# A change to a kernel

A Trainium2 kernel in raw Bass. Each change is traced through the code before it is run; then its result is given, and at the end why.

## The inputs

From the reference program:

~~~python
D_MODEL = 1024
BATCH = 1
SEQ = 256
DEPTH = 2
N_A_LAYERS = (DEPTH + 1) // 2
N_B_LAYERS = DEPTH // 2
DIFF_HEAD_DIM = 64
DIFF_V_DIM = 2 * DIFF_HEAD_DIM
DIFF_HEADS = D_MODEL // DIFF_V_DIM
MOBA_HEAD_DIM = 64
MOBA_HEADS = D_MODEL // MOBA_HEAD_DIM
MOBA_BLOCK = 256
MOBA_TOPK = 3
D_FF = 4 * D_MODEL
REL_BUCKETS = 32
REL_MAX_DIST = 128
REL_HEADS = 2 * DIFF_HEADS
Q_BLOCK = 128
DEEPNORM_ALPHA = (2 * DEPTH) ** 0.25
DEEPNORM_BETA = (8 * DEPTH) ** -0.25
LN_EPS = 1e-5
DEPTH_2 = 1
RET_HEADS = 4
RET_DK = 256
RET_DV = 256
RET_CHUNK = 128
MLA_HEADS = 8
MLA_NOPE = 128
MLA_ROPE = 64
MLA_V = 128
MLA_Q_LORA = 384
MLA_KV_LORA = 256
ATTN_BLOCK = 128
ROPE_THETA = 10000.0
N_GROUPS = 4
EXPERTS_PER_GROUP = 8
TOP_K = 2
D_EXPERT = 256
EPS = 1e-6
RET_QK_W = RET_HEADS * RET_DK
RET_V_W = RET_HEADS * RET_DV
MLA_V_W = MLA_HEADS * MLA_V
SPLITS = [RET_QK_W, RET_QK_W, RET_V_W, RET_V_W, MLA_Q_LORA, MLA_KV_LORA, MLA_ROPE, D_MODEL, D_MODEL]
IN_W = sum(SPLITS)
def setup_inputs(seed=0):
    out = dict(first_inputs(seed))
    for name, value in second_inputs(seed + 1).items():
        if name != "x":
            out[name + "_2"] = value
    return out
def setup_inputs(seed=0):
    import zlib
    import numpy as np
    out = dict(_drawn_inputs(seed))
    spreads = {}
    factors = {'lam_a': 8.0,
     'subln_a': 7.066,
     'b_ada_2': 2.784,
     'norm1_2': 6.261,
     'norm2_2': 4.839,
     'q_norm_2': 8.0,
     'kv_norm_2': 8.0,
     'b_grp_2': 6.046,
     'b_exp_2': 5.93,
     'final_norm_2': 2.834}
    for name, (base, spread) in spreads.items():
        noise = np.random.default_rng([zlib.crc32(name.encode()), seed]).standard_normal(out[name].shape)
        drawn = base * np.exp(spread * noise) if base else spread * noise
        out[name] = __import__('jax').numpy.asarray(drawn.astype(out[name].dtype))
    for name, factor in factors.items():
        out[name] = (out[name] * factor).astype(out[name].dtype)
    return out
~~~

## The kernel

This version passes the check below. Parts that the changes do not touch are left out, as marked.

~~~python
import math
from contextlib import ExitStack
import numpy as np
import concourse.bass as bass
from concourse import mybir
D = 1024
KT = D // 128
SEQ = 256
QT = SEQ // 128
D_FF = 4096
PAIRS = D_FF // 256
RING = 4
# ... lines 13 to 18 left out
EXPERTS = 32
SLOTS = 32
ROUNDS = SEQ // SLOTS
QUADS = EXPERTS // 4
CHUNKS = ROUNDS * QUADS
# ... lines 24 to 80 left out
def program(nc, A):
# ... lines 82 to 84 left out
    with ctx:
# ... lines 86 to 108 left out
        scr = sb("scr", [128, 2, 1536])
        mod = sb("mod", [128, 6144])
# ... lines 111 to 115 left out
        with nc.sbuf_tensor("chunk_tabs", [128, 8 + 72], i32) as chunk_tabs:
            tabs = chunk_tabs
# ... lines 118 to 163 left out
        o_mla = mod[:, 0:2048].rearrange("p (q n) -> p q n", q=2)
# ... lines 165 to 177 left out
        sel, gsel = (carve(0, QT, 128) for _ in range(2))
        hid_e = carve(0, 256)
        silu_e = carve(0, 256)
        turned = carve(0, 512)
        y_hi, y_lo = (x_lo[:, 4 * i:4 * i + 4, :].rearrange("p (a b) t -> p a (b t)", a=2) for i in range(2))
        place_t = hid_hi[:, 0, 0, :]
        w3_slots = [stage[:, :, :].rearrange("p a b -> p (a b)"), mod[:, 0:2048], big[:, 0:2048], big[:, 2048:4096]]
        w2_slots = [big[:, 4096:6144], v_tm[:, :, :].rearrange("p a b -> p (a b)"), mod[:, 2048:4096],
                    o_tm[:, :, :].rearrange("p a b -> p (a b)")]
        upto = carve(1, QUADS, QUADS)
        steps_of = carve(1, QUADS, ROUNDS)
# ... lines 189 to 191 left out
        shift_f = carve(1, 72)
        passed = q_t[:, 0:3, :].rearrange("p a b -> p (a b)")[:, 0:576].rearrange("p (i s) -> p i s", s=QUADS)
# ... lines 194 to 198 left out
        gates, picked, posn = (carve(1, QT, EXPERTS) for _ in range(3))
        w_rt = carve(1, KT, 36)
        now = sb("now", [128, 8])
        gate_now = sb("gate_now", [128, 8])
        slot_gate = sb("slot_gate", [128, 1])
        warm = sb("warm", [128, 1])
        squares = scr[:, 0, 0:1024]
        y_f = [k_t[:, 4 * half:4 * half + 4, 128:256] for half in range(2)]
# ... lines 207 to 220 left out
        pp = ctx.enter_context(nc.psum_tensor("pp", [128, 2, 512], f32))
        tp = ctx.enter_context(nc.psum_tensor("tp", [128, 2, 512], f32))
        ret_bank = [acc[:, i, :] for i in (0, 2, 1, 3)]
        up_bank, turn_bank, y_bank = pp[:, 0, :], pp[:, 1, :], (tp[:, 0, :], tp[:, 1, :])
# ... lines 225 to 229 left out
        S = {n: sem(n) for n in """
# ... lines 231 to 234 left out
            dve_chain act_chain pool_chain lam_ready lam_exp lam_done c_silu ada_step ada_done mod_mm mod_done modc_done
# ... lines 236 to 239 left out
            sel_ready gsel_ready xe_ready xe_done w1_full w1_moved w1_used w3_used w2_used w3_full w2_full silu_done hid_done turn_ready turned_done y0_ready y0_scaled y1_scaled y0_done y1_done y0_low y1_low
# ... lines 241 to 271 left out
        def _(sp):
# ... lines 273 to 286 left out
            for layer in range(2):
# ... lines 288 to 301 left out
                down = A["w_down"][layer, :, :]
                def up_cols(j):
                    load(b + max(2 * j - 1, 0), up[:, :, 256 * j:256 * j + 256])
                def down_rows(j):
                    load(b + min(2 * j + 2, 31), down[j * 256:(j + 1) * 256, :].rearrange("(k p) n -> p k n", p=128))
# ... lines 307 to 335 left out
            def load_w1(s, e):
                load_part(w1_slots[:, (4 if s else 0) + e, :], w1[4 * s + e, :, :, :], w1_here[e] if s else S["w1_full"])
            def load_w3(s, e):
                load_part(w3_slots[e], w3[4 * s + e, :, :, :], S["w3_full"])
            def load_w2(s, e):
                load_part(w2_slots[e], w2[4 * s + e, :, :, :], S["w2_full"])
# ... lines 342 to 373 left out
            for s in range(1, QUADS):
                done = sp.value_load(tabs[0:1, s - 1:s], min_val=1, max_val=CHUNKS)
                sp.wait_ge(S["w3_used"], done)
                for e in range(4):
                    load_w3(s, e)
                sp.wait_ge(S["w2_used"], done)
                for e in range(4):
                    load_w2(s, e)
                if s + 1 < QUADS:
                    sp.wait_ge(S["w1_moved"], 4 * s + 1)
# ... lines 384 to 392 left out
        def _(pool):
# ... lines 394 to 407 left out
            pool.dma_start(lam_rows, bass.AP(A["lam_a"].tensor, 0, [[0, 128], [1, 256]])).then_inc(S["lam_in"], 16)
            pool.wait_ge(S["bias_copied"], 1)
            pool.dma_start(A["bias_dram"], bias_rows.unsqueeze(1).to_broadcast([16, COPIES, 512]))\
# ... lines 411 to 413 left out
            link(pool.memset(mod[:, :], 0.0))
            pool.dma_start(mod[0:1, :], A["b_ada_2"]).then_inc(S["badd_in"], 16)
            pool.wait_ge(S["bias_dram"], 16)
            t = A["bias_dram"].tensor
            for a in range(GROUPS):
                src = bass.AP(t, 127 + (512 - RUN) * a, [[512 - 1, RUN], [COPIES * 512, 16], [1, 256]])
# ... lines 420 to 427 left out
            def rows(src_g, src_b, i):
                pool.dma_start(rows_g, bass.AP(src_g.tensor, i * 1024, [[0, 128], [1, 1024]]))\
                    .then_inc(S["rowsg_in"], 16)
                pool.dma_start(rows_b, bass.AP(src_b.tensor, i * 1024, [[0, 128], [1, 1024]]))\
# ... lines 432 to 448 left out
            pool.dma_start(rows_g, bass.AP(A["norm2_2"].tensor, 0, [[0, 128], [1, 1024]]))\
                .then_inc(S["rowsg_in"], 16)
            pool.dma_start(rows_b, bass.AP(A["final_norm_2"].tensor, 0, [[0, 128], [1, 1024]]))\
# ... lines 452 to 457 left out
            pool.memset(turned, 0.0).then_inc(S["turned_done"], 1)
            pool.wait_ge(S["turned_done"], 1)
            pool.wait_ge(S["half_used"], half_index(B_WO + 3, 1) + 1)
            link(pool.tensor_copy(place_t, turned[:, 0:256]))
            pool.memset(slot_gate[:, :], 0.0).then_inc(S["w1_moved"], 1)
            pool.tensor_copy(y_lo[:, 0, :], turned).then_inc(S["y0_low"], 1)
            pool.tensor_copy(y_lo[:, 1, :], turned).then_inc(S["y1_low"], 1)
            pool.wait_ge(S["trips_ready"], 1)
            for s in range(1, QUADS):
                done = pool.value_load(tabs[0:1, s - 1:s], min_val=1, max_val=CHUNKS)
                pool.wait_ge(w1_here[0], 16 * s)
                pool.wait_ge(S["w1_used"], done)
                for e in range(4):
                    if e:
                        pool.wait_ge(w1_here[e], 16 * s)
                    pool.tensor_copy(w1_slots[:, e, :], w1_slots[:, 4 + e, :]).then_inc(S["w1_moved"], 1)
        @block.tensor
        def _(pe):
# ... lines 476 to 554 left out
            def tile_first_out(b, turn, filler, cuts=(0, 512, 1024)):
# ... lines 556 to 562 left out
                base = inputs[0]
                inputs[0] += 4
                busy(filler)
                pe.wait_ge(S["x_split"], base + 1)
                for j in range(4):
# ... lines 568 to 570 left out
                    if j == 1:
                        turn()
                pe.wait_ge(S["x_split"], base + 3)
# ... lines 574 to 577 left out
                for i in range(1, 4):
                    if i == 2:
                        pe.wait_ge(S["x_split"], base + 4)
# ... lines 581 to 752 left out
            def mlp(layer):
                b = B_MLP[layer]
                base = inputs[0]
                inputs[0] += 4
                def before(j):
                    if j < 2:
                        pe.wait_ge(S["x_split"], base + 3 + j)
# ... lines 760 to 770 left out
                def down(v):
                    pe.wait_ge(S["hid_ready"], PAIRS * layer + v + 1)
                    for j in range(4):
                        if j % 2 == 0:
                            half_ready(b + 2 * v + 2, j // 2)
                        for q in range(QT):
                            last = down_part(v, j, q)
                        if j % 2 == 1:
                            last.then_inc(S["half_used"], 1)
                up(0)
                for v in range(PAIRS - 1):
# ... lines 782 to 784 left out
                    down(v)
# ... lines 786 to 813 left out
            for part in range(2):
                for j in range(8):
                    at = 1024 * part + 128 * j
                    last = pe.matmul(pp[:, 0, 8 * part + j:8 * part + j + 1], mod[:, at:at + 128],
                                     con("ones")[:, 0:1], start=True, stop=True)
            last.then_inc(S["mod_mm"], 1)
            def mod_rows(part):
                if part:
                    pe.wait_ge(S["mod_done"], 2 * part)
                for half in range(2):
                    at = 2048 + 1024 * part + 512 * half
                    pe.matmul(pp[:, half, :], con("ones"), mod[:, at:at + 512], start=True, stop=True)\
# ... lines 826 to 1015 left out
                    if kt % 4 == 0:
                        emptied(turned_at - 2 + kt // 4)
                    pe.matmul(pp[:, q, 0:36], q_t[:, kt, q * 128:(q + 1) * 128], w_rt[:, kt, :],
                              start=(kt == 0), stop=False)
                return pe.matmul(pp[:, q, 0:36], con("ones", 1), brow[0:1, 0:36], start=False, stop=True)
            def residual_in(q):
                for half in range(2):
                    pe.matmul(acc[:, 2 * q + half, :], ident, h_tm[:, q, 512 * half:512 * half + 512],
                              start=True, stop=False)
            for q in range(QT):
                last = logits(q, turn_rows(q))
            last.then_inc(S["lg_ready"], 1)
            residual_in(0)
            pe.wait_ge(S["mask_ready"], 1)
            pe.matmul(pp[:, 0, 0:32], con("tri"), picked[:, 0, :], start=True, stop=True)
            pe.matmul(pp[:, 0, 32:64], con("ones"), picked[:, 0, :], start=True, stop=False)
            pe.matmul(pp[:, 0, 32:64], con("tri"), picked[:, 1, :], start=False, stop=True)
            pe.matmul(pp[:, 0, 64:96], con("ones"), picked[:, 0, :], start=True, stop=False)
            pe.matmul(pp[:, 0, 64:96], con("ones"), picked[:, 1, :], start=False, stop=True).then_inc(S["pos_ready"], 1)
            def gather(half):
                for j in range(4):
                    f = slice(512 * half + 128 * j, 512 * half + 128 * j + 128)
                    for q in range(QT):
                        last = pe.matmul(y_bank[half][:, 128 * j:128 * j + 128], u_tm[:, q, f], sel[:, q, :],
                                         start=(q == 0), stop=(q == 1))
                last.then_inc(S["xe_ready"], 1)
            pe.wait_ge(S["u_done"], QT)
            pe.wait_ge(S["sel_ready"], 1)
            gather(0)
            gather(1)
            residual_in(1)
            pe.wait_ge(S["trips_ready"], 1)
            chunks = pe.value_load(tabs[0:1, 7:8], min_val=QUADS, max_val=CHUNKS)
            def combine(half, stop=False, tiles=range(QT)):
                for q in tiles:
                    for y in (y_hi, y_lo):
                        last = pe.matmul(acc[:, 2 * q + half, :], place_t[:, 128 * q:128 * q + 128], y[:, half, :],
                                         start=False, stop=stop and y is y_lo)
                return last
            def up(part, weight):
                for kt in range(KT):
                    for e in range(4):
                        last = pe.matmul(up_bank[32 * e:32 * e + 32, 256 * part:256 * part + 256],
# ... lines 1059 to 1090 stand in the diff
                                             turned[:, 128 * f + 32 * e:128 * f + 32 * e + 32],
# ... lines 1092 to 1097 stand in the diff
            for q in range(QT):
                combine(1, stop=True, tiles=[q]).then_inc(S["sums_ready"], 1)
        @block.scalar
        def _(act):
            groups = [0]
            def copied(dsts, scales=None, shifts=None):
                g = groups[0]
                groups[0] += 1
                act.wait_ge(S["tp_ready"], g + 1)
                off = 0
                for i, dst in enumerate(dsts):
                    n = dst.shape[1] if len(dst.shape) == 2 else dst.shape[1] * dst.shape[2]
                    src = tp[:, g % 2, off:off + n]
                    if len(dst.shape) == 3:
                        src = src.rearrange("p (a b) -> p a b", a=dst.shape[1])
                    if scales is None:
                        last = act.activation(dst, src, ACT.Copy)
                    elif shifts is None:
                        last = act.activation(dst, src, ACT.Identity, scale=scales[i])
                    else:
                        last = act.activation(dst, src, ACT.Identity, scale=scales[i], bias=shifts[i])
                    off += n
                last.then_inc(S["tp_done"], 1)
            def to_feature_major(dst, scale=None, shift=None, fast=True):
                for q in range(QT):
                    for half in range(2):
                        fs = range(4 * half, 4 * half + 4)
                        if scale is None:
                            copied([dst[:, 4 * half:4 * half + 4, q * 128:(q + 1) * 128]])
                        else:
                            copied([dst[:, f, q * 128:(q + 1) * 128] for f in fs], [scale(f) for f in fs],
                                   None if shift is None else [shift(f) for f in fs])
            inputs = [0]
            plain = [0]
            def to_input_plain(scale=None, parts=None, count=4, out=x_hi, order=halves_of_tiles()):
                at = plain[0] % 4
                for place in (order[at:at + count] if parts is None else map(quarter, parts)):
                    g = groups[0]
                    groups[0] += 1
                    assert g == PLAIN[plain[0]]
                    plain[0] += 1
                    act.wait_ge(S["tp_ready"], g + 1)
                    dst = out[(slice(None),) + place]
                    src = tp[:, g % 2, :].rearrange("p (a b) -> p a b", a=dst.shape[1])
                    if scale is None:
                        last = act.activation(dst, src, ACT.Copy)
# ... lines 1144 to 1155 left out
            def high_part(b, k):
# ... lines 1157 to 1162 left out
                act.activation(shaped(high_half(b, k), raw), raw, ACT.Copy).then_inc(S["hi_ready"], 1)
# ... lines 1164 to 1177 left out
            act.activation(bias_rows, pp[0:16, 0, :], ACT.Copy).then_inc(S["bias_copied"], 1)
# ... lines 1179 to 1188 left out
            def attention(layer):
                b = B_ATT[layer]
                high(b + 2, n=2)
                if layer == 0:
                    act.wait_ge(S["vec_mm"], 1)
                    act.activation(vec[:, :], pp[:, 1, 0:128], ACT.Copy).then_inc(S["vec_done"], 1)
                high(b + 4)
                used(b + 3)
                act.activation(v_tm[:, 0, :], acc[:, 0:2, :].rearrange("p a b -> p (a b)"), ACT.Copy)
                act.activation(v_tm[:, 1, :], acc[:, 2:4, :].rearrange("p a b -> p (a b)"), ACT.Copy)\
# ... lines 1199 to 1206 left out
                def queries(i):
                    used(b + 4 + 2 * i)
                    act.activation(q_t[:, 2 * i:2 * i + 2, :].rearrange("p a b -> p (a b)"), pp[:, 0, :], ACT.Copy)\
# ... lines 1210 to 1213 left out
                def out(c):
                    if layer == 0:
                        act.wait_ge(S["o_ready"], c + 1)
                        act.activation(o_tm[:, :, 128 * c:128 * c + 128], head_banks(c)[:, :, 384:512], ACT.Copy)\
# ... lines 1218 to 1278 left out
            def norm_input(i, gain, shift):
                def scaled(*halves):
                    to_input(lambda f: column(gain, 8 * (i // 2) + f), lambda f: column(shift, 8 * (i // 2) + f),
                             halves)
                norm_root(i, 0)
                if i == 1:
                    scaled(0, 1)
                    norm_root(i, 1)
                    high(B_ATT[1] + 1)
                    scaled(0, 1)
                    return
                scaled(0)
                norm_root(i, 1)
                scaled(1)
                scaled(0, 1)
# ... lines 1294 to 1313 left out
            def mod_rows(part):
                for half in range(2):
                    at = 2048 + 1024 * part + 512 * half
                    act.wait_ge(S["mod_mm"], 2 * part + half + 2)
                    act.activation(mod[:, at:at + 512], pp[:, half, :], ACT.Copy).then_inc(S["mod_done"], 1)
# ... lines 1319 to 1346 left out
            for q in range(QT):
                act.activation(lat[:, q, 0:384], acc[:, 2 * q, 0:384], ACT.Copy)
                act.activation(lat[:, q, 384:640], acc[:, 2 * q + 1, 0:256], ACT.Copy)
                for x in range(2):
                    last = act.activation(lat[:, q, 640 + 128 * x:768 + 128 * x].rearrange("p (r c) -> p r c", r=4),
                                          acc[:, 2 * q + 1, 256 + 32 * x:288 + 32 * x].unsqueeze(1)
                                          .to_broadcast([128, 4, 32]), ACT.Copy)
# ... lines 1354 to 1363 left out
            for pair in range(4):
                act.wait_ge(S["uq_ready"], pair + 1)
                act.activation(qn_t[:, 2 * pair:2 * pair + 2, :].rearrange("p a b -> p (a b)"), pp[:, pair % 2, :],
                               ACT.Copy).then_inc(S["uq_done"], 1)
            act.wait_ge(S["uq_done"], 6)
            for pair in range(4):
                act.wait_ge(S["uq_ready"], 6 + pair + 1)
                act.activation(kn_t[:, 2 * pair:2 * pair + 2, :].rearrange("p a b -> p (a b)"), pp[:, pair % 2, :],
                               ACT.Copy).then_inc(S["uq_done"], 1)
            high(rqk_block(3))
            act.wait_ge(S["ukv_used"], 1)
            banks_out(v_mla, ACT.Copy, S["vmla_done"])
# ... lines 1376 to 1391 left out
            def values_out(half):
                used(B_RV + 2 * half + 1)
                act.wait_ge(S["rk_done"], 4)
                half_out(half, v_tm, ACT.Copy, S["rv_done"])
# ... lines 1396 to 1399 left out
            for h in range(4):
                act.wait_ge(S["y_ready"], h + 1)
                act.activation(o_tm[:, :, 256 * h:256 * h + 256], ret_bank[h].rearrange("p (a b) -> p a b", a=2),
                               ACT.Copy).then_inc(S["y_done"], 1)
# ... lines 1404 to 1435 left out
            mod_rows(3)
            high(B_MO + 2, n=2)
            used(B_RO + 3)
            to_input_plain(count=2, out=late_pair[0], order=tiles_of_halves())
            high(B_WO, n=2)
            to_input_plain(count=2, out=late_pair[0], order=tiles_of_halves())
            high(B_WO + 2, n=2)
            def router_squares(q):
                act.wait_ge(S["res_ready"], q + 1)
                act.activation(squares, h_tm[:, q, :], ACT.Square, accum_out=sv[:, 6 + q:7 + q])\
                    .then_inc(S["sq2_done"], 1)
            def router_root(q):
                act.wait_ge(S["r_stat"], 2 + q + 1)
                act.activation(rstd[:, q:q + 1], sr[:, q:q + 1], ACT.Sqrt).then_inc(S["r_rstd"], 1)
            def router_rows(q):
                act.wait_ge(S["u_ready"], q + 1)
                act.activation(u_tm[:, q, :].rearrange("p (k j) -> p j k", k=KT),
                               o_tm[:, q, :].rearrange("p (j k) -> p j k", k=KT), ACT.Copy).then_inc(S["u_done"], 1)
            def router_turned(q):
                for half in range(2):
                    copied([q_t[:, 4 * half:4 * half + 4, q * 128:(q + 1) * 128]])
            act.activation(warm[:, :], rstd[:, 0:1], ACT.Sqrt)
            router_squares(0)
            router_root(0)
            router_turned(0)
            router_rows(0)
            router_squares(1)
            router_root(1)
            router_turned(1)
            router_rows(1)
            act.wait_ge(S["lg_max"], 1)
            for q in range(QT):
                last = act.activation(group_exp[:, q, :], lg_groups[:, q, :], ACT.Exp, bias=group_top[:, q:q + 1],
                                      accum_out=group_sum[:, q:q + 1])
            last.then_inc(S["lg_exp"], 1)
            act.wait_ge(S["lg_m2"], 1)
            act.activation(ratio, gap, ACT.Exp).then_inc(S["lg_e2"], 1)
            def take_gathered(half):
                act.activation(xe[:, 4 * half:4 * half + 4, 0:128], y_bank[half].rearrange("p (a b) -> p a b", a=4),
                               ACT.Copy).then_inc(S["xe_done"], 1)
            for half in range(2):
                act.wait_ge(S["xe_ready"], half + 1)
# ... lines 1478 to 1500 stand in the diff
                act.activation(rstd[:, q:q + 1], sr[:, q:q + 1], ACT.Sqrt).then_inc(S["r_rstd"], 1)
        @block.vector
        def _(dve):
            n = [0]
            def link(ins):
                n[0] += 1
                ins.then_inc(S["dve_chain"], 1)
                dve.wait_ge(S["dve_chain"], n[0])
            def column(name, i=0):
                at = VEC[name][0] + i
                return vec[:, at:at + 1]
            def used(b):
                dve.wait_ge(S["half_used"], half_index(b, 1) + 1)
            inputs = [0]
            input_groups = [g + i for g in SHIFTED_AT for i in range(4)]
            plain = [0]
            def split_plain(scale=None, parts=None, count=4, out=x_pair, order=halves_of_tiles()):
                at = plain[0] % 4
                for place in (order[at:at + count] if parts is None else map(quarter, parts)):
                    g = PLAIN[plain[0]]
                    plain[0] += 1
                    dve.wait_ge(S["xh_ready"], plain[0])
                    hi, lo = out[0][(slice(None),) + place], out[1][(slice(None),) + place]
                    src = tp[:, g % 2, :].rearrange("p (a b) -> p a b", a=hi.shape[1])
                    if scale is None:
                        last = dve.tensor_tensor(lo, src, hi, ALU.subtract)
                    else:
                        last = dve.scalar_tensor_tensor(lo, src, scale, hi, ALU.mult, ALU.subtract)
                    last.then_inc(S["tp_split"], 1)
            def split_part():
                n = inputs[0]
                g, (q, half) = input_groups[n], divmod(n % 4, 2)
                inputs[0] += 1
                dve.wait_ge(S["tp_done"], turns_done(g))
                at = slice(4 * half, 4 * half + 4), slice(q * 128, (q + 1) * 128)
                link(dve.tensor_copy(x_hi[:, at[0], at[1]], x_f[:, n % 2, :, :]))
                dve.tensor_tensor(x_lo[:, at[0], at[1]], x_f[:, n % 2, :, :], x_hi[:, at[0], at[1]],
                                  ALU.subtract).then_inc(S["x_split"], 1)
            def split_input(n=4):
                for _ in range(n):
                    split_part()
            def low_part(b, k):
# ... lines 1543 to 1547 left out
                dve.tensor_tensor(shaped(low_half(b, k), raw), raw, shaped(high_half(b, k), raw),
                                  ALU.subtract).then_inc(S["lo_ready"], 1)
# ... lines 1550 to 1553 left out
            def ada(start, end):
                for i in range(start, end):
# ... lines 1556 to 1562 left out
                    part = mod[:, j * 1024:(j + 1) * 1024]
# ... lines 1564 to 1570 left out
            def mixing():
                dve.wait_ge(S["lam_exp"], 1)
                link(dve.tensor_tensor(lam_s[:, 0:1], lam_s[:, 3:4], lam_s[:, 2:3], ALU.subtract))
# ... lines 1574 to 1587 left out
            def attention(layer):
# ... lines 1589 to 1652 left out
                def heads_scale(first, last, count):
                    if layer == 0:
                        dve.wait_ge(S["osq_rstd"], count)
                        for q in range(QT):
                            o3 = o_tm[:, q, 128 * first:128 * last].rearrange("p (h d) -> p h d", d=128)
                            r = head_rstd[:, q, first:last].unsqueeze(2).to_broadcast([128, last - first, 128])
# ... lines 1659 to 1737 left out
            def layer_norm(i, b):
                if i:
                    dve.wait_ge(S["h_done"], i)
                def normalise(q):
                    dve.wait_ge(S["ln_rstd"], QT * i + q + 1)
                    dve.tensor_scalar(o_tm[:, q, :], o_tm[:, q, :], mv[:, q, 0:1], rstd[:, q:q + 1],
                                      ALU.subtract, ALU.mult).then_inc(S["ln_out"], 1)
# ... lines 1745 to 1757 left out
            def mlp(layer):
                b = B_MLP[layer]
                def square(v):
# ... lines 1761 to 1770 left out
                    dve.tensor_tensor(hid_lo[:, v % 2, :, :].rearrange("p a b -> p (a b)"), h, hi,
                                      ALU.subtract).then_inc(S["hid_ready"], 1)
# ... lines 1773 to 1796 left out
            def last_norm(q):
                link(dve.scalar_tensor_tensor(o_tm[:, q, :], o_tm[:, q, :], mv[:, q, 0:1], rows_g,
                                              ALU.subtract, ALU.mult))
# ... lines 1800 to 1831 left out
            def rotate(out1, out2, bank, cos, sin, done, count, tmp):
# ... lines 1833 to 1835 left out
                dve.tensor_tensor(a, x, cos.unsqueeze(1).to_broadcast([128, 2, 256]), ALU.mult)
                link(dve.tensor_tensor(b, x, sin.unsqueeze(1).to_broadcast([128, 2, 256]), ALU.mult))
                dve.tensor_tensor(out1, a[:, 0, :], b[:, 1, :], ALU.subtract)
                dve.tensor_tensor(out2, a[:, 1, :], b[:, 0, :], ALU.add).then_inc(done, 1)
                dve.wait_ge(done, count)
            tmp = mod[:, 0:1024].rearrange("p (a b) -> p a b", a=2)
# ... lines 1842 to 1889 left out
            def first(c):
                banks = acc[:, 2 * (c % 2):2 * (c % 2) + 2, 0:384]
                soft_first(16 + c, c % 2, ((slice(0, 384), banks,
                                            con("mask").unsqueeze(1).to_broadcast([128, 2, 384])),), MLA_SCALE)
# ... lines 1894 to 1937 left out
            for q in range(QT):
                for h in range(4):
                    j = 4 * q + h
                    cols = slice(256 * h, 256 * h + 256)
                    last = dve.tensor_scalar(o_tm[:, q, cols], o_tm[:, q, cols], mv[:, j, 0:1], rstd[:, j:j + 1],
                                             ALU.subtract, ALU.mult)
# ... lines 1944 to 1982 left out
            link(dve.scalar_tensor_tensor(mod[:, 4096:5120], mod[:, 4096:5120], 1.0, rows_g, ALU.add, ALU.mult))
# ... lines 1984 to 1992 left out
            def residual(q):
                bank = acc[:, 2 * q:2 * q + 2, :].rearrange("p a b -> p (a b)")
                link(dve.tensor_tensor(o_tm[:, q, :], bank, mod[:, 2048:3072], ALU.mult))
                dve.tensor_tensor(h_tm[:, q, :], h_tm[:, q, :], o_tm[:, q, :], ALU.add).then_inc(S["res_ready"], 1)
            def residual_half(q, half):
                cols = slice(512 * half, 512 * half + 512)
                link(dve.tensor_tensor(o_tm[:, q, cols], acc[:, 2 * q + half, :],
                                       mod[:, 2048 + 512 * half:2560 + 512 * half], ALU.mult))
                return dve.tensor_tensor(h_tm[:, q, cols], h_tm[:, q, cols], o_tm[:, q, cols], ALU.add)
            def scale(q):
                dve.wait_ge(S["res_ready"], q + 1)
                link(dve.tensor_tensor(o_tm[:, q, :], h_tm[:, q, :], mod[:, 4096:5120], ALU.mult))
            def shift(q):
                dve.wait_ge(S["r_rstd"], 2 + q + 1)
                dve.scalar_tensor_tensor(o_tm[:, q, :], o_tm[:, q, :], rstd[:, q:q + 1], mod[:, 3072:4096],
# ... lines 2008 to 2016 left out
            quads, rounds = (con("iota")[:, 0:n] for n in (QUADS, ROUNDS))
            link(dve.tensor_scalar(limits, rounds, float(SLOTS), None, ALU.mult))
            link(dve.tensor_tensor(upto, quads.unsqueeze(2).to_broadcast([128, QUADS, QUADS]),
                                   quads.unsqueeze(1).to_broadcast([128, QUADS, QUADS]), ALU.is_ge))
# ... lines 2021 to 2033 left out
            def of_groups(t):
                return t.unsqueeze(2).to_broadcast([128, 8, 8])
            def of_tiles(t):
                return t.unsqueeze(2).to_broadcast([128, QT, 4])
            order8 = con("order").unsqueeze(1).to_broadcast([128, 8, 8])
            order4 = con("order")[:, 0:4].unsqueeze(1).to_broadcast([128, QT, 4])
# ... lines 2040 to 2052 left out
            dve.tensor_tensor(gap, best2, best1, ALU.subtract).then_inc(S["lg_m2"], 1)
# ... lines 2054 to 2062 left out
            dve.wait_ge(S["pos_ready"], 1)
            pos = pp[:, 0, 0:64].rearrange("p (q e) -> p q e", q=2)
            iota = con("iota")
            def by_slot(t):
                return t[:, :, :].rearrange("p q (e n) -> p (q e) n", e=4)
            def select():
                dve.tensor_tensor(by_slot(sel), iota[:, 1:SLOTS + 1].unsqueeze(1).to_broadcast([128, 8, SLOTS]),
                                  now[:, :].unsqueeze(2).to_broadcast([128, 8, SLOTS]), ALU.is_equal)\
                    .then_inc(S["sel_ready"], 1)
            def of_tile(t):
                return t[:, :].rearrange("p (q e) -> p q e", q=QT)
            link(dve.scalar_tensor_tensor(of_tile(now), pos[:, :, 0:4], 1.0, picked[:, :, 0:4], ALU.add, ALU.mult))
            select()
            dve.scalar_tensor_tensor(posn, pos, 1.0, picked, ALU.add, ALU.mult)
            totals = pp[:, 0, 64:96].rearrange("p (s e) -> p s e", e=4)
            link(dve.tensor_reduce(most, totals, AX.X, ALU.max))
            link(dve.scalar_tensor_tensor(steps_of, most.unsqueeze(2).to_broadcast([128, QUADS, ROUNDS]), 1.0,
                                          limits.unsqueeze(1).to_broadcast([128, QUADS, ROUNDS]), ALU.max, ALU.is_gt))
            link(dve.tensor_reduce(counts, steps_of, AX.X, ALU.add))
            link(dve.tensor_tensor(steps_of, upto, counts.unsqueeze(1).to_broadcast([128, QUADS, QUADS]), ALU.mult))
            ends, quad_f = tabs_f[:, 0:8], tabs_f[:, 8:80]
            link(dve.tensor_reduce(ends, steps_of, AX.X, ALU.add))
            every_end = ends.unsqueeze(1).to_broadcast([128, 72, QUADS])
            link(dve.tensor_tensor(passed, iota.unsqueeze(2).to_broadcast([128, 72, QUADS]), every_end, ALU.is_ge))
            link(dve.tensor_reduce(quad_f, passed, AX.X, ALU.add))
            link(dve.tensor_scalar(quad_f, quad_f, float(QUADS - 1), None, ALU.min))
            dve.tensor_copy(tabs[:, :], tabs_f).then_inc(S["trips_ready"], 1)
            link(dve.tensor_tensor(passed, passed, every_end, ALU.mult))
            link(dve.tensor_reduce(base_f, passed, AX.X, ALU.max))
            link(dve.tensor_tensor(shift_f, iota, base_f, ALU.subtract))
            link(dve.tensor_scalar(shift_f, shift_f, float(SLOTS), None, ALU.mult))
            dve.wait_ge(S["lg_e2"], 1)
            dve.wait_ge(S["lg_exp"], 1)
            dve.reciprocal(group_sum, group_sum)
            link(dve.tensor_scalar(first_gate, ratio, 1.0, None, ALU.add))
            dve.tensor_tensor(group_one, group_one, of_tiles(group_sum), ALU.mult)
            link(dve.reciprocal(first_gate, first_gate))
            link(dve.tensor_tensor(first_gate, first_gate, chosen, ALU.mult))
            link(dve.tensor_tensor(second_gate, first_gate, ratio, ALU.mult))
            dve.tensor_tensor(first_at, first_at, of_groups(first_gate), ALU.mult)
            link(dve.tensor_tensor(second_at, second_at, of_groups(second_gate), ALU.mult))
            link(dve.tensor_tensor(gates.rearrange(of_expert, e=8), first_at, second_at, ALU.add))
            link(dve.tensor_copy(of_tile(gate_now), gates[:, :, 0:4]))
# ... lines 2106 to 2140 stand in the diff
                fin[0] += 1
                ins.then_inc(S["final_chain"], 1)
                dve.wait_ge(S["final_chain"], fin[0])
            def final_half(q, half):
                dve.wait_ge(S["sums_ready"], 1 if half == 0 else 2 + q)
                return dve.bn_stats(st6[:, q, half, :], acc[:, 2 * q + half, :])
            def final_stats(q):
                flink(final_half(q, 1))
                flink(dve.bn_aggr(mv[:, q, :], st6[:, q, :, :].rearrange("p a b -> p (a b)")))
                flink(dve.scalar_tensor_tensor(sv[:, q:q + 1], mv[:, q, 0:1], mv[:, q, 0:1], mv[:, q, 1:2],
                                               ALU.mult, ALU.add))
                flink(dve.tensor_scalar(sv[:, q:q + 1], sv[:, q:q + 1], EPS, None, ALU.add))
                dve.reciprocal(sr[:, q:q + 1], sv[:, q:q + 1]).then_inc(S["r_stat"], 1)
            def final_rows(q):
                dve.wait_ge(S["r_rstd"], 4 + q + 1)
                for half in range(2):
                    cols = slice(512 * half, 512 * half + 512)
                    dve.scalar_tensor_tensor(h_tm[:, q, cols], acc[:, 2 * q + half, :], rstd[:, q:q + 1],
                                             rows_b[:, cols], ALU.mult, ALU.mult).then_inc(S["out_ready"], 1)
            final_half(0, 0)
            final_half(1, 0)
            final_stats(0)
            final_stats(1)
            final_rows(0)
            final_rows(1)
def constant_tables():
    f = np.float32
    t = {"ident": np.eye(128, dtype=f)}
    pos = np.arange(SEQ, dtype=f)
    def rope(dim, copies):
        inv = (f(10000.0) ** (-np.arange(0, dim, 2, dtype=f) / f(dim))).astype(f)
        angle = pos[None, :] * inv[:, None]
        return [np.tile(fn(angle.astype(f)).astype(f), (copies, 1)) for fn in (np.cos, np.sin)]
    t["cos_ret"], t["sin_ret"] = rope(256, 1)
    t["cos_mla"], t["sin_mla"] = rope(64, 4)
    log_gamma = np.log1p(-np.exp2(-5.0 - np.arange(4, dtype=f))).astype(f)
    rel = np.arange(SEQ, dtype=f)[None, :] - np.arange(128, dtype=f)[:, None]
    decay = [np.where(rel >= 0, np.exp(g * np.maximum(rel, 0)), 0) * 256 ** -0.5 for g in log_gamma]
    t["decay"] = np.concatenate(decay, axis=1)
    i = np.arange(128)
    t["tri"] = (i[:, None] < i[None, :]).astype(f)
    t["ones"] = np.ones((128, 128), f)
    t["iota"] = np.tile(np.arange(72, dtype=f), (128, 1))
# ... lines 2184 to 2214 left out
~~~

## The check

Each version is built for the chip and then run in the instruction-level simulator with its race detector on. The run must end, and the outputs must be finite and agree with the reference within bounds. A version can fail by a data race, a semaphore race, a deadlock, NaN or inf, wrong values, a read of memory that it has not written, or a refusal by the build. The simulator fills memory that was never written with NaN and refuses most reads of bytes that still belong to an earlier tile.

## Change 1, to the kernel above

~~~diff
--- before.py
+++ after.py
@@ -1059,32 +1059,18 @@
                                          xe[:, kt, 32 * e:32 * e + 32], weight(e, slice(256 * kt, 256 * kt + 256)),
                                          start=(kt == 0), stop=(kt == KT - 1))
                 return last
-            with pe.Fori(0, chunks) as i:
-                quad = pe.value_load(tabs[0:1, bass.ds(i + 8, 1)], min_val=0, max_val=QUADS - 1)
-                pe.wait_ge(S["w1_full"], 64)
-                pe.wait_ge(S["w1_moved"], quad * 4 + 1)
-                pe.wait_ge(S["xe_done"], i * 2 + 2)
+            def first_up():
                 up(0, lambda e, cols: w1_slots[:, e, cols]).then_inc(S["w1_used"], 1)
-                pe.wait_ge(S["w3_full"], quad * 64 + 64)
+            def third_up():
                 up(1, lambda e, cols: w3_slots[e][:, cols]).then_inc(S["w3_used"], 1)
-                pe.wait_ge(S["sel_ready"], i + 2)
-                pe.wait_ge(S["y0_low"], i + 1)
-                gather(0)
-                combine(0)
-                pe.wait_ge(S["y1_low"], i + 1)
-                combine(1)
-                pe.wait_ge(S["gsel_ready"], i + 1)
-                pe.wait_ge(S["hid_done"], i + 1)
+            def turn():
                 for f in range(2):
                     pe.transpose(turn_bank[:, 128 * f:128 * f + 128], hid_e[:, 128 * f:128 * f + 128], ident)
                 for q in range(QT):
                     last = pe.transpose(turn_bank[:, 256 + 128 * q:384 + 128 * q], gsel[:, q, :], ident)
                 last.then_inc(S["turn_ready"], 1)
-                gather(1)
-                pe.wait_ge(S["w2_full"], quad * 64 + 64)
-                pe.wait_ge(S["turned_done"], i + 2)
+            def down():
                 for half in range(2):
-                    pe.wait_ge(S["xe_done"], i * 2 + 3 + half)
                     for f in range(2):
                         for e in range(4):
                             last = pe.matmul(y_bank[half][32 * e:32 * e + 32, :],
@@ -1092,6 +1078,45 @@
                                              w2_slots[e][:, 1024 * f + 512 * half:1024 * f + 512 * half + 512],
                                              start=(f == 0), stop=(f == 1))
                     last.then_inc(S["y0_ready" if half == 0 else "w2_used"], 1)
+            pe.wait_ge(S["w1_full"], 64)
+            pe.wait_ge(S["w1_moved"], 1)
+            pe.wait_ge(S["xe_done"], 2)
+            first_up()
+            pe.wait_ge(S["w3_full"], 64)
+            third_up()
+            pe.wait_ge(S["sel_ready"], 2)
+            pe.wait_ge(S["y0_low"], 1)
+            gather(0)
+            pe.wait_ge(S["y1_low"], 1)
+            gather(1)
+            pe.wait_ge(S["gsel_ready"], 1)
+            pe.wait_ge(S["hid_done"], 1)
+            turn()
+            with pe.Fori(1, chunks) as i:
+                quad = pe.value_load(tabs[0:1, bass.ds(i + 8, 1)], min_val=0, max_val=QUADS - 1)
+                pe.wait_ge(S["w1_moved"], quad * 4 + 1)
+                pe.wait_ge(S["xe_done"], i * 2 + 2)
+                first_up()
+                quad_before = pe.value_load(tabs[0:1, bass.ds(i + 7, 1)], min_val=0, max_val=QUADS - 1)
+                pe.wait_ge(S["w2_full"], quad_before * 64 + 64)
+                pe.wait_ge(S["turned_done"], i + 1)
+                down()
+                pe.wait_ge(S["w3_full"], quad * 64 + 64)
+                third_up()
+                pe.wait_ge(S["sel_ready"], i + 2)
+                pe.wait_ge(S["y0_low"], i + 1)
+                gather(0)
+                combine(0)
+                pe.wait_ge(S["y1_low"], i + 1)
+                gather(1)
+                combine(1)
+                pe.wait_ge(S["gsel_ready"], i + 1)
+                pe.wait_ge(S["hid_done"], i + 1)
+                turn()
+            pe.wait_ge(S["w2_full"], 64 * QUADS)
+            pe.wait_ge(S["turned_done"], chunks + 1)
+            pe.wait_ge(S["xe_done"], chunks * 2 + 2)
+            down()
             pe.wait_ge(S["y0_low"], chunks + 1)
             combine(0, stop=True).then_inc(S["sums_ready"], 1)
             pe.wait_ge(S["y1_low"], chunks + 1)
@@ -1478,23 +1503,38 @@
                 take_gathered(half)
             act.wait_ge(S["trips_ready"], 1)
             chunks = act.value_load(tabs[0:1, 7:8], min_val=QUADS, max_val=CHUNKS)
-            with act.Fori(0, chunks) as i:
-                act.wait_ge(S["w3_used"], i + 1)
+            def take_hidden():
                 act.activation(silu_e, up_bank[:, 0:256], ACT.Silu).then_inc(S["silu_done"], 1)
-                act.wait_ge(S["xe_ready"], i * 2 + 3)
-                take_gathered(0)
-                act.wait_ge(S["turn_ready"], i + 1)
+            def take_turned():
                 act.activation(turned[:, 0:256], turn_bank[:, 0:256], ACT.Copy)
                 act.activation(turned[:, 256:512], turn_bank[:, 256:512], ACT.Copy,
                                accum_out=slot_gate[:, 0:1]).then_inc(S["turned_done"], 1)
+            def round_output(half):
+                act.activation(y_hi[:, half, :].rearrange("p (a b) -> p a b", a=4), y_f[half], ACT.Copy)\
+                    .then_inc(S[f"y{half}_done"], 1)
+            act.wait_ge(S["w3_used"], 1)
+            take_hidden()
+            act.wait_ge(S["xe_ready"], 3)
+            take_gathered(0)
+            act.wait_ge(S["xe_ready"], 4)
+            take_gathered(1)
+            act.wait_ge(S["turn_ready"], 1)
+            take_turned()
+            with act.Fori(1, chunks) as i:
+                for half in range(2):
+                    act.wait_ge(S[f"y{half}_scaled"], i)
+                    round_output(half)
+                act.wait_ge(S["w3_used"], i + 1)
+                take_hidden()
+                act.wait_ge(S["xe_ready"], i * 2 + 3)
+                take_gathered(0)
                 act.wait_ge(S["xe_ready"], i * 2 + 4)
                 take_gathered(1)
-                act.wait_ge(S["y0_scaled"], i + 1)
-                act.activation(y_hi[:, 0, :].rearrange("p (a b) -> p a b", a=4), y_f[0], ACT.Copy)\
-                    .then_inc(S["y0_done"], 1)
-                act.wait_ge(S["y1_scaled"], i + 1)
-                act.activation(y_hi[:, 1, :].rearrange("p (a b) -> p a b", a=4), y_f[1], ACT.Copy)\
-                    .then_inc(S["y1_done"], 1)
+                act.wait_ge(S["turn_ready"], i + 1)
+                take_turned()
+            for half in range(2):
+                act.wait_ge(S[f"y{half}_scaled"], chunks)
+                round_output(half)
             act.activation(warm[:, :], slot_gate[:, :], ACT.Sqrt)
             for q in range(QT):
                 act.wait_ge(S["r_stat"], 4 + q + 1)
@@ -2106,35 +2146,67 @@
             dve.wait_ge(S["trips_ready"], 1)
             chunks = dve.value_load(tabs[0:1, 7:8], min_val=QUADS, max_val=CHUNKS)
             base = n[0]
-            with dve.Fori(0, chunks) as i:
+            def gated():
+                dve.tensor_tensor(by_slot(gsel), by_slot(sel), gate_now[:, :].unsqueeze(2).to_broadcast([128, 8, SLOTS]),
+                                  ALU.mult).then_inc(S["gsel_ready"], 1)
+            def next_slots(at, quad):
+                dve.tensor_copy(of_tile(gate_now), gates[:, :, bass.ds(quad * 4, 4)])
+                dve.tensor_tensor(of_tile(now), posn[:, :, bass.ds(quad * 4, 4)],
+                                  shift_f[:, at].unsqueeze(2).to_broadcast([128, QT, 4]), ALU.subtract)\
+                    .then_inc(S["dve_chain"], 1)
+            def hidden():
+                by_row, by_part = "p (j k) -> p j k", "p (k j) -> p j k"
+                dve.tensor_tensor(hid_e.rearrange(by_part, k=2), silu_e.rearrange(by_row, k=2),
+                                  up_bank[:, 256:512].rearrange(by_row, k=2), ALU.mult).then_inc(S["hid_done"], 1)
+            def scaled(half):
+                last_row = mod[:, 5120 + 512 * half:5632 + 512 * half].rearrange("p (a b) -> p a b", a=4)
+                dve.scalar_tensor_tensor(y_f[half], y_bank[half].rearrange("p (a b) -> p a b", a=4),
+                                         slot_gate[:, 0:1], last_row, ALU.mult, ALU.mult)\
+                    .then_inc(S[f"y{half}_scaled"], 1)
+            def rest_output(half):
+                dve.tensor_tensor(y_lo[:, half, :].rearrange("p (a b) -> p a b", a=4), y_f[half],
+                                  y_hi[:, half, :].rearrange("p (a b) -> p a b", a=4), ALU.subtract)\
+                    .then_inc(S[f"y{half}_low"], 1)
+            quad = dve.value_load(tabs[0:1, 9:10], min_val=0, max_val=QUADS - 1)
+            gated()
+            dve.wait_ge(S["gsel_ready"], 1)
+            next_slots(slice(1, 2), quad)
+            dve.wait_ge(S["dve_chain"], base + 1)
+            dve.wait_ge(S["xe_ready"], 2)
+            select()
+            dve.wait_ge(S["silu_done"], 1)
+            hidden()
+            dve.wait_ge(S["turned_done"], 2)
+            dve.tensor_scalar(place_t, turned[:, 256:512], 0.0, None, ALU.is_gt)
+            with dve.Fori(1, chunks) as i:
                 quad = dve.value_load(tabs[0:1, bass.ds(i + 9, 1)], min_val=0, max_val=QUADS - 1)
                 dve.wait_ge(S["sel_ready"], i + 1)
-                dve.tensor_tensor(by_slot(gsel), by_slot(sel), gate_now[:, :].unsqueeze(2).to_broadcast([128, 8, SLOTS]),
-                                  ALU.mult).then_inc(S["gsel_ready"], 1)
+                gated()
                 dve.wait_ge(S["gsel_ready"], i + 1)
-                dve.tensor_copy(of_tile(gate_now), gates[:, :, bass.ds(quad * 4, 4)])
-                dve.tensor_tensor(of_tile(now), posn[:, :, bass.ds(quad * 4, 4)],
-                                  shift_f[:, bass.ds(i + 1, 1)].unsqueeze(2).to_broadcast([128, QT, 4]), ALU.subtract)\
-                    .then_inc(S["dve_chain"], 1)
+                next_slots(bass.ds(i + 1, 1), quad)
                 dve.wait_ge(S["dve_chain"], i + (base + 1))
                 dve.wait_ge(S["xe_ready"], i * 2 + 2)
                 select()
+                dve.wait_ge(S["y0_ready"], i)
+                scaled(0)
+                dve.wait_ge(S["y0_done"], i)
+                rest_output(0)
+                dve.wait_ge(S["w2_used"], i)
+                scaled(1)
+                dve.wait_ge(S["y1_done"], i)
+                rest_output(1)
                 dve.wait_ge(S["silu_done"], i + 1)
-                by_row, by_part = "p (j k) -> p j k", "p (k j) -> p j k"
-                dve.tensor_tensor(hid_e.rearrange(by_part, k=2), silu_e.rearrange(by_row, k=2),
-                                  up_bank[:, 256:512].rearrange(by_row, k=2), ALU.mult).then_inc(S["hid_done"], 1)
+                hidden()
                 dve.wait_ge(S["turned_done"], i + 2)
                 dve.tensor_scalar(place_t, turned[:, 256:512], 0.0, None, ALU.is_gt)
-                for half in range(2):
-                    dve.wait_ge(S["y0_ready" if half == 0 else "w2_used"], i + 1)
-                    last_row = mod[:, 5120 + 512 * half:5632 + 512 * half].rearrange("p (a b) -> p a b", a=4)
-                    dve.scalar_tensor_tensor(y_f[half], y_bank[half].rearrange("p (a b) -> p a b", a=4),
-                                             slot_gate[:, 0:1], last_row, ALU.mult, ALU.mult)\
-                        .then_inc(S[f"y{half}_scaled"], 1)
-                    dve.wait_ge(S[f"y{half}_done"], i + 1)
-                    dve.tensor_tensor(y_lo[:, half, :].rearrange("p (a b) -> p a b", a=4), y_f[half],
-                                      y_hi[:, half, :].rearrange("p (a b) -> p a b", a=4), ALU.subtract)\
-                        .then_inc(S[f"y{half}_low"], 1)
+            dve.wait_ge(S["y0_ready"], chunks)
+            scaled(0)
+            dve.wait_ge(S["y0_done"], chunks)
+            rest_output(0)
+            dve.wait_ge(S["w2_used"], chunks)
+            scaled(1)
+            dve.wait_ge(S["y1_done"], chunks)
+            rest_output(1)
             dve.wait_ge(S["rowsb_in"], 80)
             fin = [0]
             def flink(ins):
~~~

### Trace

1. The diff, in order.
   - PE: the body is split into `first_up`, `third_up`, `turn`, `down`. Chunk 0 is peeled, `down` for chunk i-1 moves into trip i, `Fori` starts at 1, and a last `down` follows. Banks: `up_bank` pp[0], `turn_bank` pp[1], `y_bank` tp[0] and tp[1], and `acc`.
   - ACT: `take_hidden`, `take_turned`, `round_output`; chunk 0 is peeled, and rounding of chunk i-1 opens trip i.
   - DVE: `gated`, `next_slots`, `hidden`, `scaled`, `rest_output`; chunk 0 is peeled, the output of chunk i-1 comes after `select()`, and an epilogue is added. `slot_gate`, `y_f`, `y_hi`, `y_lo`, `place_t`, `gsel` and `sel` now live across a trip.

2. Counts entering trip 1.
   - `xe_done`: 2 before, 2 in the prologue, so 4; PE waits i*2+2 = 4.
   - `sel_ready`: 1, then 2 after the peeled `select()`; trip 1 makes 3 and PE waits 3.
   - `turned_done`: Pool 1, ACT 2; PE's `down` waits i+1 = 2.
   - `dve_chain`: base+1 in the prologue; trip 1 waits 1+base+1 after its own increment.
   - `xe_ready` is 4 and DVE waits 4; ACT then waits 5 and 6, met by the two gathers of trip 1.
   - `y0_ready` and `w2_used` reach 1 in trip 1, where DVE waits i = 1. `y0_low` is Pool's 1 plus 1, and PE waits 2.

3. Counts at the end, with chunks = 8. The last trip is i = 7. `xe_done` ends at 2+2+14 = 18 and PE waits 8*2+2 = 18. `turned_done` ends at 9, the wait value. The last `down` makes `y0_ready` and `w2_used` 8, the DVE epilogue waits 8, ACT waits `y0_scaled` 8, and `y0_low` becomes 9 = chunks+1. Every total agrees.

4. Table indices. `quad_before` reads `tabs[i+7]`: at i = 1 that is entry 8, the quad of chunk 0, just past the entry 7 that holds the chunk count. DVE's peeled load of entry 9 is the quad of chunk 1, with `shift_f[:, 1:2]`. At chunks = 64 the last DVE index is 72, inside 80 columns. `shift_f` column 64 is inside 72. The last `down` waits 64*8 = 512. Every quad has at least one chunk, through `1.0 ... ALU.max, ALU.is_gt`, so the last chunk belongs to quad 7.

5. Can the weight loads deadlock? At the first chunk of quad s, SP waits `w3_used >= done`, met by the previous trip, and loads w3 before it waits on `w2_used`. PE does `down()` of the previous chunk before `w3_full`, so `w2_used` reaches `done` in that trip. That `down` needs only w2 of quad s-1. For w1 of quad s, staging can be held by `w2_used >= tabs[s-2]`, reached in trip tabs[s-2], which precedes trip tabs[s-1] since the counts are strictly increasing. Nothing waits in a circle.

6. Can w2 be replaced under a delayed reader? SP waits `w2_used`, incremented by the last half-1 matmul of `down`, and matmuls complete in program order by the Trainium skill's TensorE page. The half-0 reads are therefore complete too. `w2_full` cannot mix quads, because the next load is issued only after that count.

7. tp banks. In trip i, gathered chunk i still sits in both banks until `xe_done >= 2i+2`, waited before `first_up`; `down` then overwrites. `gather(0)` overwrites tp[0] only after `y0_low >= i+1`, which `rest_output(0)` raises after `scaled(0)` has read the bank. `gather(1)` waits `y1_low` likewise. While DVE reads tp[0], PE may write tp[1] in half 1 of `down`; the PSUM page of the Trainium skill gives separate banks as free of collision.

8. pp banks. `first_up` of trip i follows `hid_done >= i` from the previous `turn` wait, so both silu and `hidden` have left pp[0]. `third_up` opens another group in that bank, but the first half is already complete and clearing bits leaves its data. `turn` rewrites pp[1] after PE has seen `turned_done >= i+1`, the end of ACT's last read. Both pp banks close.

9. Is `slot_gate` overwritten before `scaled` reads it? Chunk i-1's value is read in trip i. ACT writes the next value in `take_turned`, after `turn_ready >= i+1`; PE's `turn` waits `hid_done >= i+1`, and DVE issues `hidden()` after both `scaled` and both `rest_output` calls. `rest_output(1)` waits on `y1_done`, which ACT raises only after `y1_scaled`. The read ends before the write.

10. `place_t` and `turned`. DVE writes `place_t` for chunk i after `turned_done >= i+2`, downstream of PE's combines of trip i. The combines of trip i thus see chunk i-1, beside y of chunk i-1. DVE's read of `turned` ends before the y counts of the next trip, and ACT rewrites `turned` only after that trip's `hid_done` and PE's `down`. Pool's reads of `turned` end before PE's waits `y0_low >= 1` and `y1_low >= 1`, which precede the peeled `turn`.

11. `y_f`, `y_hi`, `y_lo`. `scaled(0)` in the next trip follows `y0_done` and the DVE's own `rest_output`. ACT's `round_output` follows `y0_scaled`, downstream of `down`, which PE issues after the previous trip's combines. No half of y is replaced while PE still needs it.

12. The peeled `gated()` lost its wait on `sel_ready` 1. Does it read `sel` early? The write in the earlier `select()` is followed on DVE by a dozen `link` calls, each waiting for a later instruction of the FIFO; `posn`, written just after `select()`, is covered the same way. The wait for `gsel_ready` 1 then guards `gate_now`, and `xe_ready` 2 guards `sel` against the first gathers. In the loop, `gsel` is rewritten after `turned_done >= i+1` of the previous trip.

13. `hid_e`, `silu_e`, `xe`. `hidden(i)` follows `turned_done >= i+1`, so PE has transposed the old `hid_e`. Silu of chunk i follows `w3_used >= i+1`, past `hid_done >= i`. ACT refills `xe` only on `xe_ready` from gathers placed after `third_up`. Each has a single ordered writer.

14. Does ACT's new order stall? In trip i ACT first needs `y0_scaled` and `y1_scaled` of i; DVE needs `y0_ready`, `y0_done`, `w2_used`. PE supplies `y0_ready` and `w2_used` from `down`, before anything that needs silu of chunk i, and ACT raises `y0_done` itself once it has `y0_scaled`. The cycle is open.

15. Values and legality. Dropping the zero combine of the old first trip leaves acc at its residual seed, opened with `start=True`; chunk sums add in the same order, and `stop=True` stays last. Operands and engines are those of the old statements. A loop start of 1 and waits at `chunks * 2 + 2` are new forms of a known call; the printed lines show no rule against them.

16. Forecast. The riskiest access is `scaled()` reading `slot_gate` a trip late, closed by `hid_done` before `turn`. The counts agree at the first and last trips, and no unordered pair was found. The version should pass, the remaining doubt lying in register use and loop forms not printed.

Verdict before the run: it passes the check (chance of passing: 85 in 100).

### Result

The version passed the check.

## Why change 1 passed

A near version failed with a data race:

~~~text
RaceCondition: Single-core race (core 0)
WRITE(scr) without proper synchronization with prior op READ(scr) which is Pool instruction #95, but this WRITE is only synchronized with Pool instructions through #93.
Prior Instruction I-690 :  PL TensorCopy out=[dt.float32r@x_lo_set+1536:[[2048, 128], [1, 512]]] in=[dt.float32@scr_set+1024:[[3072, 128], [1, 512]]]  update:S[y1_low]++1
Current Instruction I-8426 : ACT Activation wait:S[turn_ready]>=1 out=[dt.float32@scr_set+1024:[[3072, 128], [1, 256]]] in=[dt.float32@pp_set+512:[[1024, 128], [1, 256]], 0, 1, 0] func=ActivationFunctionType.Copy 
~~~

From that version to this one:

~~~diff
--- before.py
+++ after.py
@@ -1086,5 +1086,7 @@
             third_up()
             pe.wait_ge(S["sel_ready"], 2)
+            pe.wait_ge(S["y0_low"], 1)
             gather(0)
+            pe.wait_ge(S["y1_low"], 1)
             gather(1)
             pe.wait_ge(S["gsel_ready"], 1)
~~~

The place that could most easily break is the peeled first chunk, where ACT's `take_turned()` overwrites `turned`. Pool reads that buffer earlier: `pool.tensor_copy(y_lo[:, 0, :], turned).then_inc(S["y0_low"], 1)` and the same for `y_lo[:, 1, :]` with `y1_low`. ACT waits only on `turn_ready` there, so the order must come through PE.

In the passing kernel before the change, PE waited `y0_low` and `y1_low` at `i + 1` ahead of its combines, and those stood before the transposes that raise `turn_ready`. The peeled chunk has no combines. This version still keeps `pe.wait_ge(S["y0_low"], 1)` and `pe.wait_ge(S["y1_low"], 1)` before `turn()`, so both Pool copies have completed before ACT can write.

The near version differs by exactly these two lines. Its message names the pair: Pool's I-690, reading the 512 columns of scr at offset 1024 and updating `y1_low`, against ACT's I-8426, which waits `turn_ready>=1` and writes 256 columns from the same offset. ACT was synchronized with Pool only through #93, while the read is #95. The deciding rule, that a write needs a chain of waits from an earlier read on another engine, comes from the message.

On a chip. No chip run of this version is shown, and a pass in the simulator leaves that open.

The trace in hindsight. The forecast was right. Step 10 decided it: Pool's reads end before PE's waits on `y0_low` and `y1_low`, "which precede the peeled `turn`". The near version's message confirms that edge. Step 16 instead names `slot_gate` as the riskiest access; the `hid_done` edge it cites does hold, though the near version failed at `turned`.

Two false steps. Step 1 says that `y_f`, `y_hi`, `y_lo` and `gsel` now live across a trip; in the new loop each is written and last read within one trip, while `turned`, which step 1 leaves out, does cross from `take_turned` to the next trip's `down`. Step 12 says the earlier `select()` is "followed on DVE by a dozen `link` calls"; recounted from `select()` to the peeled code, the printed calls are nineteen. The conclusions stand.

The counts of steps 2 and 3 recompute. Step 5's staging of w1 by `w2_used >= tabs[s-2]` rests partly on left-out lines. The pass settles step 16's doubt over registers and loop forms for the build and the simulator.

To carry over. When a loop's first trip is peeled and a consumer drops out of it, list the waits that stood with that consumer and check which other accesses, such as another engine's earlier reads of a reused buffer, were ordered only through them.
